# A change to a kernel

A Trainium2 kernel in Tile. Each change is traced through the code before it is run; then its result is given, and at the end why.

## The inputs

From the reference program:

~~~python
D_MODEL = 1024
BATCH = 1
SEQ = 1024
DEPTH = 1
N_MIXERS = 3
RMS_EPS = 1e-6
BLOCK = 128
NEG = -1e30
SWA_HEAD_DIM = 64
SWA_HEADS = D_MODEL // SWA_HEAD_DIM
SWA_KV_HEADS = SWA_HEADS // 8
SWA_GROUP = SWA_HEADS // SWA_KV_HEADS
WINDOW = 128
SB_HEAD_DIM = 64
SB_HEADS = D_MODEL // SB_HEAD_DIM
RET_QK_DIM = 256
RET_HEADS = D_MODEL // RET_QK_DIM
RET_V_DIM = 2 * RET_QK_DIM
D_FF = 4 * D_MODEL
N_A = len(range(0, DEPTH, N_MIXERS))
N_B = len(range(1, DEPTH, N_MIXERS))
N_C = len(range(2, DEPTH, N_MIXERS))
kernel_name = "hybrid_swa_stickbreak_retnet_trunk"
_drawn_inputs = setup_inputs
def setup_inputs(seed: int = 0) -> dict:
    key = jax.random.key(seed)
    ks = jax.random.split(key, 16)
    def dense(k, shape):
        return jax.random.normal(k, shape, jnp.float32) * (shape[-2] ** -0.5)
    def gain(k, shape):
        return 1.0 + 0.02 * jax.random.normal(k, shape, jnp.float32)
    swa_qkv_dim = (SWA_HEADS + 2 * SWA_KV_HEADS) * SWA_HEAD_DIM
    ret_in_dim = 2 * RET_HEADS * RET_QK_DIM + 2 * RET_HEADS * RET_V_DIM
    return {
        "x": jax.random.normal(ks[0], (BATCH, SEQ, D_MODEL), jnp.float32),
        "attn_norm": gain(ks[1], (DEPTH, D_MODEL)),
        "mlp_norm": gain(ks[2], (DEPTH, D_MODEL)),
        "final_norm": gain(ks[3], (D_MODEL,)),
        "swa_w_qkv": dense(ks[4], (N_A, D_MODEL, swa_qkv_dim)),
        "swa_sinks": 0.5 * jax.random.normal(ks[5], (N_A, SWA_HEADS), jnp.float32),
        "swa_w_o": dense(ks[6], (N_A, SWA_HEADS * SWA_HEAD_DIM, D_MODEL)),
        "sb_w_qkv": dense(ks[7], (N_B, D_MODEL, 3 * SB_HEADS * SB_HEAD_DIM)),
        "sb_w_o": dense(ks[8], (N_B, SB_HEADS * SB_HEAD_DIM, D_MODEL)),
        "ret_w_in": dense(ks[9], (N_C, D_MODEL, ret_in_dim)),
        "ret_w_o": dense(ks[10], (N_C, RET_HEADS * RET_V_DIM, D_MODEL)),
        "mlp_w_up": dense(ks[11], (DEPTH, D_MODEL, D_FF)),
        "mlp_w_down": dense(ks[12], (DEPTH, D_FF, D_MODEL)),
    }
def setup_inputs(seed=0):
    import zlib
    import numpy as np
    out = dict(_drawn_inputs(seed))
    spreads = {}
    factors = {'attn_norm': 5.903, 'mlp_norm': 8.462, 'final_norm': 26.979, 'swa_sinks': 82.082}
    for name, (base, spread) in spreads.items():
        noise = np.random.default_rng([zlib.crc32(name.encode()), seed]).standard_normal(out[name].shape)
        drawn = base * np.exp(spread * noise) if base else spread * noise
        out[name] = __import__('jax').numpy.asarray(drawn.astype(out[name].dtype))
    for name, factor in factors.items():
        out[name] = (out[name] * factor).astype(out[name].dtype)
    return out
~~~

## The kernel

This version passes the check below. Parts that the changes do not touch are left out, as marked.

~~~python
import numpy as np
import concourse.bass as bass
import concourse.tile as tile
from concourse import mybir
F32 = mybir.dt.float32
F32R = mybir.dt.float32r
I32 = mybir.dt.int32
AF = mybir.ActivationFunctionType
ALU = mybir.AluOpType
AX = mybir.AxisListType
PSUM = bass.MemoryType.PSUM
P = 128
T = 1024
DM = 1024
KT = DM // P
H = 16
HD = 64
NB = T // P
DFF = 4096
NG = DFF // (2 * P)
EPS = 1e-6
WARM = 9
Q0 = 4
RATE = 5.05
SCALE = HD ** -0.5
class Ordered:
    def __init__(self, tc, engine):
        self.tc, self.engine, self.ordered, self.prev = tc, engine, False, None
    def __getattr__(self, name):
        method = getattr(self.engine, name)
        def emit(*args, **kw):
            ins = method(*args, **kw)
            if self.ordered and self.prev is not None:
                self.tc.add_manual_dep(
                    ins.ins, self.prev,
                    mybir.DependencyInfo(mybir.DependencyClass.NoSync, mybir.DependencyReason.DATA), reason="order")
            self.prev = ins.ins.name if self.ordered else None
            return ins
        return emit
class Item:
    def __init__(self, first, second):
        self.steps = [first, second] if first else [second]
    def run(self):
        while self.steps:
            self.steps.pop(0)()
def trunk(tc, xT, gains, wqkv, wo, wup, wdn, bias_d, sinks_d, ident_d, mask_d, outT):
    nc = tc.nc
    v, s, g, pe = (Ordered(tc, e) for e in (nc.vector, nc.scalar, nc.gpsimd, nc.tensor))
    const = tc.alloc_tile_pool(name="const", bufs=1)
    big = tc.alloc_tile_pool(name="big", bufs=1)
    pmm = tc.alloc_tile_pool(name="pmm", bufs=2, space=PSUM)
    def atile(dt, name):
        return big.tile([P, 1024], dt, tag="A", name=name, bufs=16)
    def qtile(dt, name):
        return big.tile([P, 1024], dt, tag="Q", name=name, bufs=8)
    def otile(dt, name):
        return big.tile([P, 1024], dt, tag="O", name=name, bufs=6)
    def wtile(dt, name):
        return big.tile([P, 1024], dt, tag="W", name=name, bufs=6)
    def rtile(name):
        return big.tile([P, 1024], F32, tag="R", name=name, bufs=3)
    def mmtile(name):
        return pmm.tile([P, 512], F32, tag="mm", name=name)
    ident = const.tile([P, P], F32, name="ident")
    ones = const.tile([P, P], F32, name="ones")
    mask = const.tile([P, P], I32, name="mask")
    gn = const.tile([P, 3, KT], F32, name="gn")
    sinks = const.tile([P, KT, 4], F32, name="sinks")
    rq = const.tile([P, NB], F32, name="rq")
    eps = const.tile([P, 1], F32, name="eps")
    v.memset(ones, 1.0)
    v.memset(eps, EPS)
    def mm(out, lhsT, rhs, start, stop, **kw):
        pe.matmul(out, lhsT=lhsT, rhs=rhs, start=start, stop=stop, **kw)
    def tr(out, in_):
        pe.transpose(out, in_, ident)
    def wsplit(raw, hi, lo, sl):
        s.copy(hi[:, sl], raw[:, sl])
        v.tensor_tensor(lo[:, sl], raw[:, sl], hi[:, sl].bitcast(F32), op=ALU.subtract)
    def wload(src, alloc, name):
        raw = rtile(f"{name}_r")
        nc.sync.dma_start(raw, src)
        hi = alloc(F32R, f"{name}_h")
        lo = alloc(F32R, f"{name}_l")
        wsplit(raw, hi, lo, slice(0, 1024))
        return hi, lo
    def mm3(ps, w, x, sl, first, last):
        wh, wl = w
        xh, xl = x
        mm(ps, wh, xh[:, sl], first, False)
        mm(ps, wh, xl[:, sl], False, False)
        mm(ps, wl, xh[:, sl], False, last)
    def wsl(w, i):
        return w[0][:, i * P:(i + 1) * P], w[1][:, i * P:(i + 1) * P]
    def colsum(ps, sq, n, first, last):
        for b in range(n):
            mm(ps[:, b:b + 1], sq[:, b * P:(b + 1) * P], ones[:, 0:1], first and b == 0, last and b == n - 1,
               skip_group_check=True)
    def rstd(ps, n, name):
        st = const.tile([P, 4, NB], F32, tag="st", name=f"{name}_st", bufs=3)
        var, y0, b_, y = (st[:, i, 0:n] for i in range(4))
        s.activation(y, ps[:, 0:n], AF.Sqrt, bias=eps, scale=1.0 / DM)
        v.tensor_scalar(var, ps[:, 0:n], 1.0 / DM, EPS, op0=ALU.mult, op1=ALU.add)
        v.reciprocal(y0, y)
        v.tensor_tensor(b_, y0, y0, op=ALU.mult)
        v.scalar_tensor_tensor(b_, b_, -0.5, var, op0=ALU.mult, op1=ALU.mult)
        v.scalar_tensor_tensor(y, b_, 1.5, y0, op0=ALU.add, op1=ALU.mult)
        return y
    def diag(rn, b0, n, dg):
        v.tensor_tensor(dg[:, 0:n * P].rearrange("p (b c) -> p b c", b=n), ident.unsqueeze(1).to_broadcast([P, n, P]),
                        rn[:, b0:b0 + n].unsqueeze(2).to_broadcast([P, n, P]), op=ALU.mult)
    def bcast(n, ps, dg):
        mm(ps[:, 0:n * P], ones, dg[:, 0:n * P], True, True)
    att = tc.alloc_tile_pool(name="att", bufs=1)
    patt = tc.alloc_tile_pool(name="patt", bufs=1, space=PSUM)
    pe.ordered = True
    s.activation(rq, ones[:, 0:NB], AF.Square)
    warm = patt.tile([P, 512], F32, tag="pt", name="warm")
    for i in range(WARM):
        mm(warm[:, 0:P], ones, ones, True, True)
    def small(tag, name):
        return patt.tile([P, 512], F32, tag=tag, name=name)
    xg = []
    psk = patt.tile([P, 4, 256], F32, tag="S", name="psk", bufs=2)
    psv = patt.tile([P, 4, 256], F32, tag="S", name="psv", bufs=2)
# ... lines 126 to 128 left out
    HALVES = (slice(0, 512), slice(512, 1024))
    wkv = [(rtile(f"{n}_r"), wtile(F32R, f"{n}_h"), wtile(F32R, f"{n}_l")) for n in ("wk", "wv")]
    def kvpart(i, sl):
        raw, hi, lo = wkv[i]
        nc.sync.dma_start(raw[:, sl], wqkv[8 + i][:, sl])
        wsplit(raw, hi, lo, sl)
    xr = [qtile(F32, f"xr{k}") for k in range(KT)]
    sqs = {0: ssq}
    def squares(k):
        if k:
            sqs[k] = big.tile([P, 1024], F32, tag="PP", name=f"sq{k}", bufs=4)
        s.activation(sqs[k], xr[k], AF.Square)
        if 0 < k < 5:
            g.tensor_tensor(ssq, ssq, sqs[k], op=ALU.add)
        if k > 5:
            v.tensor_tensor(sqs[5], sqs[5], sqs[k], op=ALU.add)
        if k == KT - 1:
            v.tensor_tensor(ssq, ssq, sqs[5], op=ALU.add)
# ... lines 147 to 149 left out
        xh = atile(F32R, f"xh{k}")
        xl = atile(F32R, f"xl{k}")
        for sl in HALVES if k == 0 else (slice(0, 1024),):
# ... lines 153 to 159 left out
        for ka, sl in ((1, slice(256, 512)), (2, slice(512, 1024))):
# ... lines 161 to 175 left out
        for ps, w in ((psk, wkv[0]), (psv, wkv[1])):
# ... lines 177 to 181 left out
    qst, o_t, live, wts = {}, {}, {}, {}
# ... lines 183 to 185 left out
    jobs = [("q", m) for m in range(KT)] + [("o", mp) for mp in range(4)]
    def item(queue, first, second):
        it = Item(first, second)
        queue.append(it)
        return it
    def misc(n, any_=True):
        while later:
            it = later.pop(0)
            if it.steps:
                it.steps.pop(0)()
        while n and (evq or (any_ and prq)):
            it = (evq or prq).pop(0)
            if it.steps:
                it.steps.pop(0)()
                later.append(it)
                n -= 1
    def flush(items):
        for it in items:
            it.run()
    def prepare(j):
        if j >= len(jobs) or j in wts:
            return
        kind, m = jobs[j]
        raw = rtile(f"w{j}_r")
        nc.sync.dma_start(raw, wqkv[m] if kind == "q" else wo[0, m])
        hi, lo = wtile(F32R, f"w{j}_h"), wtile(F32R, f"w{j}_l")
        wts[j] = (hi, lo, [item(
            prq, lambda sl=sl: s.copy(hi[:, sl], raw[:, sl]),
            lambda sl=sl: v.tensor_tensor(lo[:, sl], raw[:, sl], hi[:, sl].bitcast(F32), op=ALU.subtract))
            for sl in HALVES])
# ... lines 216 to 249 left out
                    def hi_part(ps=ps, sl=sl, a=a, b=b):
                        s.copy(a[0:64, sl], ps[0:64])
                        s.copy(b[64:128, sl], ps[64:128])
                    def lo_part(ps=ps, sl=sl, a=a, b=b):
                        v.tensor_tensor(a[64:128, sl], ps[0:64], a[0:64, sl].bitcast(F32), op=ALU.subtract)
                        v.tensor_tensor(b[0:64, sl], ps[64:128], b[64:128, sl].bitcast(F32), op=ALU.subtract)
# ... lines 256 to 263 left out
    def fill(n):
        for _ in range(n):
            if next(filler, 0) == 0:
                return False
        return True
    def u_sinks(u):
        pr, b = divmod(u, 4)
        if b == 0:
            bias = att.tile([P, 2, P], F32, tag="bias", name=f"bias{pr}", bufs=2)
            nc.sync.dma_start(bias, bias_d[pr])
            live["bias", pr] = bias
        t = att.tile([P, 4, P + 1], F32, tag="t", name=f"t{u}", bufs=4)
        sm = att.tile([P, 3, 4], F32, tag="sm", name=f"sm{u}", bufs=4)
        live["t", u], live["sm", u] = t, sm
        g.tensor_copy(t[:, :, P:P + 1], sinks[:, pr].unsqueeze(2))
        if b == 0:
            g.memset(t[:, 0:2, 0:P], -1e30)
    def u_scores(u):
        pr, b = divmod(u, 4)
        kg = pr // 4
        S = patt.tile([P, 4, 256], F32, tag="S", name=f"S{u}", bufs=2)
# ... lines 285 to 295 left out
    def u_take(u):
        b = u % 4
        S, tm = live["S", u], live["t", u][:, :, 0:P]
        if b:
            s.copy(tm, S[:, :, 0:P])
            v.copy_predicated(tm, mask_b, S[:, :, P:2 * P])
        else:
            s.copy(tm[:, 2:4], S[:, 2:4, 0:P])
            v.copy_predicated(tm[:, 0:2], mask_b[:, 0:2], S[:, 0:2, 0:P])
            v.copy_predicated(tm[:, 2:4], mask_b[:, 2:4], S[:, 2:4, P:2 * P])
    def u_bias(u):
        pr, b = divmod(u, 4)
        tm = live["t", u][:, :, 0:P]
        for bl in range(2):
            n = 2 * b + bl
            v.scalar_tensor_tensor(tm[:, 2 * bl:2 * bl + 2], tm[:, 2 * bl:2 * bl + 2], rq[:, n:n + 1],
                                   live["bias", pr], op0=ALU.mult, op1=ALU.add)
    def u_max(u):
        v.tensor_reduce(live["sm", u][:, 0], live["t", u], axis=AX.X, op=ALU.max, negate=True)
    def u_exp(u, slots):
        t, sm = live["t", u], live["sm", u]
        for i in slots:
            s.activation(t[:, i], t[:, i], AF.Exp, bias=sm[:, 0, i:i + 1], accum_out=sm[:, 1, i:i + 1])
    def u_norm(u):
        tm, sm = live["t", u][:, :, 0:P], live["sm", u]
        v.reciprocal(sm[:, 2], sm[:, 1])
        g.tensor_tensor(tm, tm, sm[:, 2].unsqueeze(2).to_broadcast([P, 4, P]), op=ALU.mult)
    def u_transpose(u):
        t = live["t", u]
        pt = patt.tile([P, 512], F32, tag="pt", name=f"pt{u}")
        for i in range(4):
            tr(pt[:, i * P:(i + 1) * P], t[:, i, 0:P])
        live["pt", u] = pt
    def u_split(u):
        pt = live["pt", u]
        hl = att.tile([P, 2, 512], F32R, tag="hl", name=f"hl{u}", bufs=2)
        live["hl", u] = hl
        s.copy(hl[:, 0], pt)
        v.tensor_tensor(hl[:, 1], pt, hl[:, 0].bitcast(F32), op=ALU.subtract)
    def u_masks(u):
        hl = live["hl", u]
        cp = []
        for nm_, co, op_ in (("cur", 1, ALU.is_ge), ("prv", -1, ALU.is_gt)):
            m_ = big.tile([P, 1024], F32R, tag="PP", name=f"{nm_}{u}", bufs=4).rearrange("p (a c) -> p a c", a=2)
            g.affine_select(out=m_.rearrange("p a (h q) -> p (a h) q", h=4),
                            in_=hl.bitcast(F32).rearrange("p a (h q) -> p (a h) q", h=4),
                            pattern=[[0, 8], [co, P]], compare_op=op_, fill=0.0,
                            base=0, channel_multiplier=-co)
            cp.append(m_)
        live["cp", u] = cp
    def u_values(u):
# ... lines 347 to 349 left out
        pv = patt.tile([P, 2, 2, P], F32, tag="pv", name=f"pv{u}")
# ... lines 351 to 360 left out
    def u_low(u):
        pv = live["pv", u]
        c = att.tile([P, 256], F32, tag="c", name=f"c{u}", bufs=2).rearrange("p (a q) -> p a q", a=2)
        live["c", u] = c
        s.copy(c[0:64], pv[64:128, :, 0])
        s.copy(c[64:128], pv[0:64, :, 1])
    def u_sum(u):
        pv, c = live["pv", u], live["c", u]
        for hd in range(2):
            rows = slice(hd * 64, hd * 64 + 64)
            v.tensor_tensor(c[rows], pv[rows, :, hd], c[rows], op=ALU.add)
    def u_high(u):
        pr, b = divmod(u, 4)
        if b == 0:
            alloc = otile if pr < 3 else ktile if pr == 3 else wtile if pr == 4 else atile
            o_t[pr] = (alloc(F32R, f"oh{pr}"), alloc(F32R, f"ol{pr}"))
        s.copy(o_t[pr][0][:, b * 256:b * 256 + 256], live["c", u].rearrange("p a q -> p (a q)"))
    def u_rest(u):
        pr, b = divmod(u, 4)
        hi, lo = (x[:, b * 256:b * 256 + 256] for x in o_t[pr])
        v.tensor_tensor(lo, live["c", u].rearrange("p a q -> p (a q)"), hi.bitcast(F32), op=ALU.subtract)
    def ktile(dt, name):
        return big.tile([P, 1024], dt, tag="K", name=name, bufs=4)
    prepare(0)
    prepare(1)
    misc(4)
    dg1 = [otile(F32, f"dg1_{hf}") for hf in range(2)]
    for hf in range(2):
        diag(rn, hf * 4, 4, dg1[hf])
    v.tensor_scalar(rq, rn, SCALE, None, op0=ALU.mult)
    kf, vT = otile(F32, "kf"), otile(F32, "vT")
    s.copy(vT, psv)
    fill(Q0)
    for hf in range(2):
        ps = small(("pv", "pt")[hf], f"n1_{hf}")
        bcast(4, ps, dg1[hf])
        s.copy(rbc[:, HALVES[hf]], ps)
        v.tensor_tensor(kf[:, HALVES[hf]], psk[:, HALVES[hf]], rbc[:, HALVES[hf]], op=ALU.mult)
    def kprep(kg, queue):
        kh = big.tile([P, 1024], F32R, tag="K", name=f"kh{kg}", bufs=4)
        kl = big.tile([P, 1024], F32R, tag="K", name=f"kl{kg}", bufs=4)
        src = slice(kg * 64, kg * 64 + 64)
        oth = slice(64 - kg * 64, 128 - kg * 64)
        def one(sl):
            s.copy(kh[src, sl], kf[src, sl])
            s.copy(kh[oth, sl], kh[src, sl].bitcast(F32))
        def two(sl):
            v.tensor_tensor(kl[src, sl], kf[src, sl], kh[src, sl].bitcast(F32), op=ALU.subtract)
            v.tensor_copy(kl[oth, sl], kl[src, sl].bitcast(F32))
        KH.append(kh)
        KL.append(kl)
        return [item(queue, lambda sl=sl: one(sl), lambda sl=sl: two(sl)) for sl in HALVES]
    def vprep(n):
        ps = small(("pt", "pv")[n % 2], f"vt{n}")
        tr(ps[:, 0:P], vT[:, n * P:(n + 1) * P])
        vv = att.tile([P, 2, 2, 64], F32R, name=f"vv{n}")
        pv_ = ps[:, 0:P].rearrange("p (g d) -> p g d", g=2)
        s.activation(vv[:, :, 0], pv_, AF.Copy, scale=rn[:, n:n + 1])
        v.scalar_tensor_tensor(vv[:, :, 1], pv_, rn[:, n:n + 1], vv[:, :, 0].bitcast(F32),
                               op0=ALU.mult, op1=ALU.subtract)
        VV.append(vv)
    flush(kprep(0, []))
    fill(8 - Q0)
# ... lines 424 to 427 left out
    NU = 4 * KT
# ... lines 429 to 431 left out
    for e in (v, s, g):
        e.ordered = True
    due = 0.0
    for i in range(-2, NU + 2):
        n3 = [0, 0, 0]
        for x in range(3):
            due += RATE / 3
            n3[x] = int(due)
            due -= n3[x]
        on = lambda u: 0 <= u < NU
        if on(i + 2):
            u_scores(i + 2)
        if on(i - 2):
            u_sum(i - 2)
        if on(i + 1):
            u_exp(i + 1, (0, 1))
        misc(1, False)
        fill(n3[0])
        if on(i + 2):
# ... lines 451 to 469 left out
        fill(n3[1])
        misc(1 + (len(prq) > 2))
        if on(i - 1):
            u_values(i - 1)
            u_low(i - 1)
        misc(1, False)
        fill(n3[2])
        if on(i + 3) and i + 3 > 2:
            u_sinks(i + 3)
    while fill(1):
        misc(1)
    misc(100)
    for e in (v, s, g):
        e.ordered = False
    patt.release()
    att.release()
    mlp = tc.alloc_tile_pool(name="mlp", bufs=1)
    dram = tc.alloc_tile_pool(name="dram", bufs=1, space=bass.MemoryType.DRAM)
    pml = tc.alloc_tile_pool(name="pml", bufs=1, space=PSUM)
    BANKS = {"X": 3, "Z": 1, "Y": 2}
    def bank(tag, name):
        if tag == "mm":
            return mmtile(name)
        return pml.tile([P, 512], F32, tag=tag, name=name, bufs=BANKS[tag])
    def pptile(dt, name):
        return big.tile([P, 1024], dt, tag="PP", name=name, bufs=4)
    def two(tile_):
        return tile_.rearrange("p (a c) -> p a c", a=2)
    def temp(name):
        return mlp.tile([P, 2, 512], F32, tag="t4", name=name, bufs=6)
    def sqtile(name):
        return mlp.tile([P, 512], F32, tag="sq", name=name, bufs=4)
    def split1(src, alloc, name):
        t = two(alloc(F32R, name))
        s.copy(t[:, 0], src)
        v.tensor_tensor(t[:, 1], src, t[:, 0].bitcast(F32), op=ALU.subtract)
        return t[:, 0], t[:, 1]
    def split2(src, alloc, name):
        hi, lo = two(alloc(F32R, f"{name}_h")), two(alloc(F32R, f"{name}_l"))
        s.copy(hi, src)
        v.tensor_tensor(lo, src, hi.bitcast(F32), op=ALU.subtract)
        return [(hi[:, i], lo[:, i]) for i in range(2)]
    def mm3b(ps, w, x, c, first, last):
        (wh, wl), (xh, xl) = w, x
        c = slice(c * P, c * P + P)
        mm(ps, wh[:, c], xh, first, False, skip_group_check=True)
        mm(ps, wh[:, c], xl, False, False, skip_group_check=True)
        mm(ps, wl[:, c], xh, False, last, skip_group_check=True)
    hd = dram.tile([KT, P, T], F32, name="hd")
    hid = dram.tile([7, NG // 2, P, 2, 512], F32, name="hid")
    stat = {}
    def stat_sum(hf):
        ps = bank("Y", f"n2s{hf}")
        parts = stat.pop(("sq", hf))
        for i, sq in enumerate(parts):
            colsum(ps, sq, 4, i == 0, i == len(parts) - 1)
        rn2 = rstd(ps, 4, f"n2_{hf}")
        dg = sqtile(f"dg2_{hf}")
        diag(rn2, 0, 4, dg)
        stat["dg", hf] = dg
    def stat_bcast(hf):
        ps = bank("Y", f"n2b{hf}")
        bcast(4, ps, stat.pop(("dg", hf)))
        return ps
    def square(m, hf):
        sl = HALVES[hf]
        sq = sqtile(f"sq2_{m}_{hf}")
        s.activation(sq, h[m][:, sl], AF.Square)
        parts = stat.setdefault(("sq", hf), [])
        if m in (0, 6, 7):
            parts.append(sq)
        else:
            (g if m < 5 else v).tensor_tensor(parts[0], parts[0], sq, op=ALU.add)
    x1, XP = [], {}
    def norm_first(rb):
        for i in range(4):
            xt = temp(f"x1_{i}")
            for e in range(2):
                m = 2 * i + e
                v.scalar_tensor_tensor(xt[:, e], h[m][:, HALVES[0]], gn[:, 1, m:m + 1], rb, op0=ALU.mult, op1=ALU.mult)
            x1.append(xt)
            XP["b11", i], XP["b21", i] = split2(xt, qtile, f"xb{i}")
    def norm_second(rb):
        xtile = [lambda dt, n: atile(dt, n)] * 16 + [lambda dt, n: ktile(dt, n)] * 4
        def alloc(dt, name):
            return xtile.pop(0)(dt, name)
        tt = {}
        for i in range(4):
            xt, ta = temp(f"x2_{i}"), temp(f"ta{i}")
            for e in range(2):
                m = 2 * i + e
                v.scalar_tensor_tensor(xt[:, e], h[m][:, HALVES[1]], gn[:, 1, m:m + 1], rb, op0=ALU.mult, op1=ALU.mult)
                nc.sync.dma_start(hd[m], h[m])
            v.tensor_tensor(ta[:, 1], xt[:, 0], x1[i][:, 0], op=ALU.subtract)
            v.tensor_tensor(ta[:, 0], xt[:, 1], ta[:, 1], op=ALU.subtract)
            XP["t2", i], XP["t1", i] = split2(ta, alloc, f"xt{i}")
            XP["b22", i] = split1(xt[:, 1], alloc, f"xc{i}")
            g.tensor_tensor(x1[i][:, 0], ta[:, 0], x1[i][:, 0], op=ALU.subtract)
            g.tensor_tensor(x1[i][:, 1], x1[i][:, 1], ta[:, 0], op=ALU.subtract)
            tt[i] = x1[i]
            XP["t3", i], XP["t4", i] = split2(tt[i], alloc, f"xu{i}")
    def ring():
        tags, n = [wtile] * 6 + [otile] * 6, [0]
        def alloc(dt, name):
            n[0] += 1
            return tags[(n[0] - 1) % 12](dt, name)
        return alloc
    walloc = ring()
    WU = {}
    def up_first(p, alloc):
        raw = two(rtile(f"wu{p}a"))
        nc.sync.dma_start(raw, wup[p, 0])
        WU["a11", p], WU["a12", p] = split2(raw, alloc, f"wa{p}")
        return raw
    def up_rest(p, raw=None):
        if raw is None:
            raw = two(rtile(f"wu{p}c"))
            nc.sync.dma_start(raw, wup[p, 0])
        rw = two(rtile(f"wu{p}b"))
        nc.sync.dma_start(rw, wup[p, 1])
        sa, sb = temp(f"sa{p}"), temp(f"sb{p}")
        g.tensor_tensor(sb[:, 0], raw[:, 0], rw[:, 0], op=ALU.subtract)
        g.tensor_tensor(sa[:, 0], rw[:, 1], sb[:, 0], op=ALU.subtract)
        g.tensor_tensor(sa[:, 1], rw[:, 0], rw[:, 1], op=ALU.add)
        WU["s2", p], WU["s1", p] = split2(sa, walloc, f"ws{p}")
        g.tensor_tensor(sb[:, 1], raw[:, 1], sa[:, 0], op=ALU.subtract)
        WU["a22", p] = split1(rw[:, 1], walloc, f"wb{p}")
        WU["s3", p], WU["s4", p] = split2(sb, walloc, f"wt{p}")
    PS, OUT = {}, {}
    TERM = {1: ("a11", "b11"), 2: ("a12", "b21"), 3: ("s4", "b22"), 4: ("a22", "t4"),
            5: ("s1", "t1"), 6: ("s2", "t2"), 7: ("s3", "t3")}
    def relu2(out, a):
        v.scalar_tensor_tensor(out, a, 0.0, a, op0=ALU.max, op1=ALU.mult)
    def up_product(n, p):
        wn, xn = TERM[n]
        key = {1: "X", 6: "X", 7: "X", 4: "X", 2: "Z", 5: "Y", 3: "Y"}[n]
        first, last = n in (1, 2, 5), n in (4, 2, 3)
        if first:
            PS[key, p] = bank(key, f"u{key}{p}")
        ps = PS[key, p]
        for i in range(4):
            mm3b(ps, WU[wn, p], XP[xn, i], i, first and i == 0, last and i == 3)
        if n == 1:
            OUT["a", p] = two(pptile(F32, f"oa{p}"))
        elif n == 6:
            OUT["b", p] = temp(f"ob{p}")
        elif n == 7:
            OUT["d", p] = temp(f"od{p}")
        elif n == 4:
            OUT["c", p] = temp(f"oc{p}")
        c11, c22 = OUT["a", p][:, 0], OUT["a", p][:, 1]
        def store(i, ap):
            nc.sync.dma_start(hid[i - 1, p // 2][:, p % 2], ap)
        if n == 1:
            s.copy(c11, ps)
        elif n == 2:
            v.tensor_tensor(c11, ps, c11, op=ALU.add)
            relu2(c11, c11)
            store(2, c11)
        elif n == 6:
            s.copy(OUT["b", p][:, 0], ps)
        elif n == 7:
            d1 = OUT["d", p][:, 0]
            s.copy(c22, ps)
            v.tensor_tensor(c22, PS["Y", p], c22, op=ALU.add)
            relu2(c22, c22)
            store(5, c22)
            v.tensor_tensor(d1, c11, c22, op=ALU.add)
            store(1, d1)
        elif n == 4:
            c21, d4 = OUT["c", p][:, 0], OUT["c", p][:, 1]
            s.activation(c21, ps, AF.Relu)
            s.activation(c21, c21, AF.Square)
            v.tensor_tensor(d4, c21, c11, op=ALU.subtract)
            store(4, d4)
            g.tensor_tensor(c21, c21, c22, op=ALU.add)
            store(7, c21)
        elif n == 3:
            c12, d6 = OUT["b", p][:, 0], OUT["b", p][:, 1]
            v.tensor_tensor(c12, ps, c12, op=ALU.add)
            relu2(c12, c12)
            v.tensor_tensor(d6, c11, c12, op=ALU.add)
            store(6, d6)
            g.tensor_tensor(c12, c12, c22, op=ALU.subtract)
            store(3, c12)
    early = [lambda dt, n: otile(dt, n)] * 6
    def ealloc(dt, name):
        return early.pop(0)(dt, name)
    woa = [wtile] * 4 + [pptile] * 4
    def wo_load(mp):
        return wload(wo[1, mp], lambda dt, n: woa.pop(0)(dt, n), f"wo1_{mp}")
    ws = [wo_load(mp) for mp in range(4)]
    for p in range(3):
        up_first(p, ealloc)
    rb = None
    for hf in range(2):
        for m in range(KT):
            ps = mmtile(f"o1_{m}_{hf}")
            for kk in range(4):
                mm3(ps, wsl(ws[m // 2], (m % 2) * 4 + kk), o_t[4 + kk], HALVES[hf], kk == 0, kk == 3)
            v.tensor_tensor(h[m][:, HALVES[hf]], ps, h[m][:, HALVES[hf]], op=ALU.add)
            square(m, hf)
            if hf == 1 and m == 1:
                stat_sum(0)
            if hf == 1 and m == 3:
                norm_first(stat_bcast(0))
    up_product(1, 0)
    stat_sum(1)
    up_product(2, 0)
    up_product(1, 1)
    rb = stat_bcast(1)
    norm_second(rb)
    up_rest(0)
    up_product(2, 1)
    up_product(1, 2)
    up_product(2, 2)
    order = [(6, 0), (5, 0), (7, 0), (6, 1), (4, 0), (3, 0), (5, 1), (7, 1), (6, 2), (4, 1), (3, 1), (5, 2), (7, 2)]
    for p in range(2, NG):
        nxt = p + 1
        if p > 2:
            order += [(6, p), (5, p), (7, p)]
        order += ([(1, nxt)] if nxt < NG else []) + [(4, p)] + ([(2, nxt)] if nxt < NG else []) + [(3, p)]
    up_rest(1)
    for n, p in order:
        if n == 6 and p == 1:
            up_rest(2)
        if (n == 6 and p > 1):
            if p + 1 < NG:
                up_rest(p + 1, up_first(p + 1, walloc))
        up_product(n, p)
    A11, A12, A21, A22 = range(4)
    DOWN = {1: (A11, A22, ALU.add), 4: (A22, None, None), 5: (A11, A12, ALU.add), 7: (A12, A22, ALU.subtract),
            2: (A21, A22, ALU.add), 3: (A11, None, None), 6: (A21, A11, ALU.subtract)}
    INTO = {1: ((0, 0, 1), (1, 1, 1)), 4: ((0, 0, 1), (1, 0, 1)), 5: ((0, 0, -1), (0, 1, 1)), 7: ((0, 0, 1),),
            2: ((1, 0, 1), (1, 1, -1)), 3: ((0, 1, 1), (1, 1, 1)), 6: ((1, 1, 1),)}
    SEQ = (1, 4, 5, 7, 2, 3, 6)
    h = []
    for m in range(KT):
        hm = atile(F32, f"hr{m}")
        nc.sync.dma_start(hm, hd[m])
        h.append(hm)
    def operands(n, gg, alloc):
        a, b, op = DOWN[n]
        xr_ = two(ktile(F32, f"hr{n}_{gg}"))
        nc.sync.dma_start(xr_, hid[n - 1, gg])
        wr = two(rtile(f"wd{n}_{gg}"))
        nc.sync.dma_start(wr, wdn[a, gg])
        if op is not None:
            w2 = two(pptile(F32, f"we{n}_{gg}"))
            nc.sync.dma_start(w2, wdn[b, gg])
            wr_, wr = wr, temp(f"wf{n}_{gg}")
            g.tensor_tensor(wr[:, 0], wr_[:, 0], w2[:, 0], op=op)
            g.tensor_tensor(wr[:, 1], wr_[:, 1], w2[:, 1], op=op)
        return split2(wr, alloc, f"dw{n}_{gg}"), split2(xr_, alloc, f"dx{n}_{gg}")
    fin = {}
    def sumsq(key, parts, hf, cols, eng):
        for m in parts:
            if key not in fin:
                fin[key] = sqtile(f"ssq3{key}")[:, 0:cols.stop - cols.start]
                s.activation(fin[key], h[m][:, cols], AF.Square)
            else:
                sq = sqtile(f"sq3_{key}_{m}")[:, 0:cols.stop - cols.start]
                s.activation(sq, h[m][:, cols], AF.Square)
                eng.tensor_tensor(fin[key], fin[key], sq, op=ALU.add)
    def finish(t0, t1, sums, tags):
        sl, n = slice(t0, t1), t1 - t0
        nb = n // P
        ps_s = bank(tags[0], f"n3_{t0}")
        for i, sq in enumerate(sums):
            colsum(ps_s, sq, nb, i == 0, i == len(sums) - 1)
        rn3 = rstd(ps_s, nb, f"n3_{t0}")
        yield
        dg = sqtile(f"dg{t0}")
        end = t1 == T
        out = [temp(f"out{t0}_{i}") for i in range(4)]
        oms = [out[m // 2][:, m % 2, 0:n] for m in range(KT)]
        for m in range(KT):
            s.activation(oms[m], h[m][:, sl], AF.Copy, scale=gn[:, 2, m:m + 1])
        diag(rn3, 0, nb, dg)
        ps = bank(tags[1], f"n3b_{t0}")
        bcast(nb, ps, dg)
        if end:
            rb3 = ps[:, 0:n]
        else:
            rb3 = sqtile(f"rb{t0}")[:, 0:n]
            s.copy(rb3, ps[:, 0:n])
        yield
        for m in range(KT):
            (v if end else g).tensor_tensor(oms[m], oms[m], rb3, op=ALU.mult)
            if m % 2:
                nc.sync.dma_start(outT[:, m - 1:m + 1, sl], out[m // 2][:, :, 0:n])
    def evac(n, ps4, c0, c1):
        for mp, ps in enumerate(ps4):
            for mb, hf, sign in INTO[n]:
                m = 2 * mp + mb
                dst = h[m][:, hf * 512 + c0:hf * 512 + c1]
                if sign > 0:
                    v.tensor_tensor(dst, ps, dst, op=ALU.add)
                else:
                    v.tensor_tensor(dst, dst, ps, op=ALU.subtract)
    def step(ps4, w, x, g_, order_):
        for mp in order_:
            mm3b(ps4[mp], w, x, mp, g_ == 0, g_ == NG - 1)
    for k, n in enumerate(SEQ[:-1]):
        tags = ("X", "X", "X", "Z") if k % 2 == 0 else ("Y", "Y", "mm", "mm")
        ps4 = [bank(t, f"d{n}_{mp}") for mp, t in enumerate(tags)]
        for gg in range(NG // 2):
            wv_, xv_ = operands(n, gg, walloc)
            for e in range(2):
                step(ps4, wv_[e], xv_[e], 2 * gg + e, range(4))
        evac(n, ps4, 0, 512)
    sumsq("a", range(KT), 0, HALVES[0], g)
    sumsq("b", range(0, KT, 2), 1, HALVES[1], g)
    n = SEQ[-1]
    keep = []
    last_tags = [wtile] * 6 + [otile] * 6 + [qtile] * 8 + [atile] * 8 + [pptile, pptile, ktile, ktile]
    banks = [bank("X", f"d{n}_{i}") for i in range(3)] + [bank("Z", f"d{n}_3")]
    ps_q = [[banks[2 * q + mp // 2][:, (mp % 2) * 256:(mp % 2) * 256 + 256] for mp in range(4)] for q in range(2)]
    def lalloc(dt, name):
        return last_tags.pop(0)(dt, name)
    todo = [finish(0, 512, [fin["a"]], ("Y", "Y"))]
    def mmq(q, e_w, e_x, g_, mp):
        (wh, wl), (xh, xl) = e_w, e_x
        c, tq = slice(mp * P, mp * P + P), slice(q * 256, q * 256 + 256)
        first, last = g_ == 0 and mp % 2 == 0, g_ == NG - 1
        ps = ps_q[q][mp]
        mm(ps, wh[:, c], xh[:, tq], first, False, skip_group_check=True)
        mm(ps, wh[:, c], xl[:, tq], False, False, skip_group_check=True)
        mm(ps, wl[:, c], xh[:, tq], False, last, skip_group_check=True)
    for gg in range(NG // 2):
        wv_, xv_ = operands(n, gg, lalloc)
        for e in range(2):
            keep.append((wv_[e], xv_[e]))
            for mp in range(4):
                mmq(0, wv_[e], xv_[e], 2 * gg + e, mp)
        if gg in (2, 4, 6):
            next(todo[0], None)
    q0 = slice(512, 768)
    evac(n, ps_q[0], 0, 256)
    sumsq("c", (1, 3, 5, 7), 1, q0, v)
    todo = [finish(512, 768, [fin["b"][:, 0:256], fin["c"]], ("Y", "Y"))]
    sq7 = []
    for mp in (0, 1, 2, 3):
        for g_ in range(NG):
            w_, x_ = keep[g_]
            if mp % 2 == 0:
                mmq(1, w_, x_, g_, mp)
            else:
                (wh, wl), (xh, xl) = w_, x_
                c, tq = slice(mp * P, mp * P + P), slice(256, 512)
                ps = ps_q[1][mp]
                mm(ps, wh[:, c], xh[:, tq], False, False, skip_group_check=True)
                mm(ps, wh[:, c], xl[:, tq], False, False, skip_group_check=True)
                mm(ps, wl[:, c], xh[:, tq], False, g_ == NG - 1, skip_group_check=True)
        if mp < 3:
            next(todo[0], None)
        dst = h[2 * mp + 1][:, 768:1024]
        v.tensor_tensor(dst, ps_q[1][mp], dst, op=ALU.add)
        if mp < 3:
            sumsq("d", (2 * mp + 1,), 1, slice(768, 1024), v)
        else:
            sq = sqtile("sq3_last")[:, 0:256]
            s.activation(sq, dst, AF.Square)
    for _ in finish(768, 1024, [fin["b"][:, 256:512], fin["d"], sq], ("mm", "mm")):
        pass
    pml.release()
    dram.release()
    mlp.release()
    pmm.release()
    big.release()
    const.release()
def kernel(**inputs):
# ... lines 842 to 845 left out
    arrays = {
        "xT": x.T.reshape(KT, P, T).transpose(1, 0, 2),
        "gains": np.stack([a["attn_norm"][0], a["mlp_norm"][0], a["final_norm"]]).reshape(3, KT, P).transpose(2, 0, 1),
        "wqkv": a["swa_w_qkv"][0].reshape(KT, P, 10, P).transpose(2, 1, 0, 3).reshape(10, P, 1024),
        "wo": a["swa_w_o"][0].reshape(2, 4, P, 4, 2, P).transpose(0, 3, 2, 4, 1, 5).reshape(2, 4, P, 1024),
        "wup": a["mlp_w_up"][0].reshape(4, 2, P, NG, 2, P).transpose(3, 4, 2, 1, 0, 5).reshape(NG, 2, P, 2, 512),
        "wdn": a["mlp_w_down"][0].reshape(NG // 2, 2, 2, P, 4, 2, P).transpose(5, 2, 0, 3, 1, 4, 6).reshape(
            4, NG // 2, P, 2, 512),
        "sinks": np.broadcast_to(a["swa_sinks"][0].reshape(1, KT, 1, 2), (P, KT, 2, 2)).reshape(P, KT, 4),
    }
    idx = np.arange(P)
    dist = idx[:, None] - idx[None, :]
    dist = np.where(dist >= 0, dist, dist + P).astype(np.float32)
    slopes = np.exp2(np.float32(-8.0) * np.arange(1, H + 1, dtype=np.float32) / np.float32(H))
    bias = -slopes[:, None, None] * dist
    arrays["bias"] = bias.reshape(KT, 2, P, P).transpose(0, 2, 1, 3)
    arrays["ident"] = np.eye(P, dtype=np.float32)
    arrays["mask"] = (idx[None, :] <= idx[:, None]).astype(np.int32)
    arrays = {n: np.ascontiguousarray(x) for n, x in arrays.items()}
    nc = _bacc.Bacc("TRN2", target_bir_lowering=False, num_devices=1, dynamic_dma_scratch_size=1024)
    d = {n: nc.dram_tensor(n, x.shape, mybir.dt.from_np(x.dtype), kind="ExternalInput").ap() for n, x in arrays.items()}
    out = nc.dram_tensor("outT", (P, KT, T), F32, kind="ExternalOutput").ap()
# ... lines 868 to 870 left out
    r = _run(nc, [arrays], core_ids=[0])
    return np.ascontiguousarray(r.results[0]["outT"].transpose(2, 1, 0).reshape(1, T, DM))
~~~

## The check

Each version is built for the chip and then run in the instruction-level simulator with its race detector on. The run must end, and the outputs must be finite and agree with the reference within bounds. A version can fail by a data race, a semaphore race, a deadlock, NaN or inf, wrong values, a read of memory that it has not written, or a refusal by the build. The simulator fills memory that was never written with NaN and refuses most reads of bytes that still belong to an earlier tile. Tile gives a tile its slot at its first write; tiles of one tag take their slots in the order in which the code first writes them, while other ready work may be reordered; a deadlock over slots is found when the kernel is built.

## Change 1, to the kernel above

~~~diff
--- before.py
+++ after.py
@@ -515,8 +515,8 @@
         mm(ps, wh[:, c], xh, first, False, skip_group_check=True)
         mm(ps, wh[:, c], xl, False, False, skip_group_check=True)
         mm(ps, wl[:, c], xh, False, last, skip_group_check=True)
-    hd = dram.tile([KT, P, T], F32, name="hd")
-    hid = dram.tile([7, NG // 2, P, 2, 512], F32, name="hid")
+    hd = [dram.tile([P, T], F32, name=f"hd{m}") for m in range(KT)]
+    hid = [[dram.tile([P, 2, 512], F32, name=f"hid{i}_{gg}") for gg in range(NG // 2)] for i in range(7)]
     stat = {}
     def stat_sum(hf):
         ps = bank("Y", f"n2s{hf}")
@@ -541,33 +541,34 @@
         else:
             (g if m < 5 else v).tensor_tensor(parts[0], parts[0], sq, op=ALU.add)
     x1, XP = [], {}
-    def norm_first(rb):
-        for i in range(4):
-            xt = temp(f"x1_{i}")
-            for e in range(2):
-                m = 2 * i + e
-                v.scalar_tensor_tensor(xt[:, e], h[m][:, HALVES[0]], gn[:, 1, m:m + 1], rb, op0=ALU.mult, op1=ALU.mult)
-            x1.append(xt)
-            XP["b11", i], XP["b21", i] = split2(xt, qtile, f"xb{i}")
-    def norm_second(rb):
-        xtile = [lambda dt, n: atile(dt, n)] * 16 + [lambda dt, n: ktile(dt, n)] * 4
-        def alloc(dt, name):
-            return xtile.pop(0)(dt, name)
-        tt = {}
-        for i in range(4):
-            xt, ta = temp(f"x2_{i}"), temp(f"ta{i}")
-            for e in range(2):
-                m = 2 * i + e
-                v.scalar_tensor_tensor(xt[:, e], h[m][:, HALVES[1]], gn[:, 1, m:m + 1], rb, op0=ALU.mult, op1=ALU.mult)
-                nc.sync.dma_start(hd[m], h[m])
-            v.tensor_tensor(ta[:, 1], xt[:, 0], x1[i][:, 0], op=ALU.subtract)
-            v.tensor_tensor(ta[:, 0], xt[:, 1], ta[:, 1], op=ALU.subtract)
-            XP["t2", i], XP["t1", i] = split2(ta, alloc, f"xt{i}")
-            XP["b22", i] = split1(xt[:, 1], alloc, f"xc{i}")
-            g.tensor_tensor(x1[i][:, 0], ta[:, 0], x1[i][:, 0], op=ALU.subtract)
-            g.tensor_tensor(x1[i][:, 1], x1[i][:, 1], ta[:, 0], op=ALU.subtract)
-            tt[i] = x1[i]
-            XP["t3", i], XP["t4", i] = split2(tt[i], alloc, f"xu{i}")
+    def norm_first(i, rb):
+        xt = temp(f"x1_{i}")
+        for e in range(2):
+            m = 2 * i + e
+            v.scalar_tensor_tensor(xt[:, e], h[m][:, HALVES[0]], gn[:, 1, m:m + 1], rb, op0=ALU.mult, op1=ALU.mult)
+        x1.append(xt)
+        XP["b11", i], XP["b21", i] = split2(xt, qtile, f"xb{i}")
+    xslots = [atile] * 16 + [ktile] * 4
+    def xalloc(dt, name):
+        return xslots.pop(0)(dt, name)
+    def norm_second(i, rb):
+        xt, ta = temp(f"x2_{i}"), temp(f"ta{i}")
+        for e in range(2):
+            m = 2 * i + e
+            stt = v.scalar_tensor_tensor(xt[:, e], h[m][:, HALVES[1]], gn[:, 1, m:m + 1], rb,
+                                         op0=ALU.mult, op1=ALU.mult)
+        for m in (2 * i, 2 * i + 1):
+            d = nc.sync.dma_start(hd[m], h[m])
+            tc.add_manual_dep(d.ins, stt.ins.name, mybir.DependencyInfo(
+                mybir.DependencyClass.Sync, mybir.DependencyReason.DATA), reason="order")
+        v.tensor_tensor(ta[:, 1], xt[:, 0], x1[i][:, 0], op=ALU.subtract)
+        v.tensor_tensor(ta[:, 0], xt[:, 1], ta[:, 1], op=ALU.subtract)
+        XP["t2", i], XP["t1", i] = split2(ta, xalloc, f"xt{i}")
+        g.tensor_tensor(x1[i][:, 0], ta[:, 0], x1[i][:, 0], op=ALU.subtract)
+        g.tensor_tensor(x1[i][:, 1], x1[i][:, 1], ta[:, 0], op=ALU.subtract)
+        XP["b22", i] = split1(xt[:, 1], xalloc, f"xc{i}")
+    def norm_third(i):
+        XP["t3", i], XP["t4", i] = split2(x1[i], xalloc, f"xu{i}")
     def ring():
         tags, n = [wtile] * 6 + [otile] * 6, [0]
         def alloc(dt, name):
@@ -581,18 +582,22 @@
         nc.sync.dma_start(raw, wup[p, 0])
         WU["a11", p], WU["a12", p] = split2(raw, alloc, f"wa{p}")
         return raw
-    def up_rest(p, raw=None):
+    SUM = {}
+    def up_sums(p, raw, alloc):
         if raw is None:
             raw = two(rtile(f"wu{p}c"))
             nc.sync.dma_start(raw, wup[p, 0])
         rw = two(rtile(f"wu{p}b"))
         nc.sync.dma_start(rw, wup[p, 1])
-        sa, sb = temp(f"sa{p}"), temp(f"sb{p}")
+        sa, sb = alloc(f"sa{p}"), alloc(f"sb{p}")
         g.tensor_tensor(sb[:, 0], raw[:, 0], rw[:, 0], op=ALU.subtract)
         g.tensor_tensor(sa[:, 0], rw[:, 1], sb[:, 0], op=ALU.subtract)
         g.tensor_tensor(sa[:, 1], rw[:, 0], rw[:, 1], op=ALU.add)
+        g.tensor_tensor(sb[:, 1], raw[:, 1], sa[:, 0], op=ALU.subtract)
+        SUM[p] = rw, sa, sb
+    def up_splits(p):
+        rw, sa, sb = SUM.pop(p)
         WU["s2", p], WU["s1", p] = split2(sa, walloc, f"ws{p}")
-        g.tensor_tensor(sb[:, 1], raw[:, 1], sa[:, 0], op=ALU.subtract)
         WU["a22", p] = split1(rw[:, 1], walloc, f"wb{p}")
         WU["s3", p], WU["s4", p] = split2(sb, walloc, f"wt{p}")
     PS, OUT = {}, {}
@@ -605,7 +610,7 @@
         key = {1: "X", 6: "X", 7: "X", 4: "X", 2: "Z", 5: "Y", 3: "Y"}[n]
         first, last = n in (1, 2, 5), n in (4, 2, 3)
         if first:
-            PS[key, p] = bank(key, f"u{key}{p}")
+            PS[key, p] = bank("mm" if n == 1 and p == 3 else key, f"u{key}{p}")
         ps = PS[key, p]
         for i in range(4):
             mm3b(ps, WU[wn, p], XP[xn, i], i, first and i == 0, last and i == 3)
@@ -619,7 +624,7 @@
             OUT["c", p] = temp(f"oc{p}")
         c11, c22 = OUT["a", p][:, 0], OUT["a", p][:, 1]
         def store(i, ap):
-            nc.sync.dma_start(hid[i - 1, p // 2][:, p % 2], ap)
+            nc.sync.dma_start(hid[i - 1][p // 2][:, p % 2], ap)
         if n == 1:
             s.copy(c11, ps)
         elif n == 2:
@@ -652,19 +657,21 @@
             store(6, d6)
             g.tensor_tensor(c12, c12, c22, op=ALU.subtract)
             store(3, c12)
-    early = [lambda dt, n: otile(dt, n)] * 6
     def ealloc(dt, name):
-        return early.pop(0)(dt, name)
+        return otile(dt, name)
     woa = [wtile] * 4 + [pptile] * 4
     def wo_load(mp):
         return wload(wo[1, mp], lambda dt, n: woa.pop(0)(dt, n), f"wo1_{mp}")
     ws = [wo_load(mp) for mp in range(4)]
     for p in range(3):
         up_first(p, ealloc)
+    for p in range(2):
+        up_sums(p, None, lambda name: two(ktile(F32, name)))
+    obanks = ["mm", "X", "mm", "X", "X"]
     rb = None
     for hf in range(2):
         for m in range(KT):
-            ps = mmtile(f"o1_{m}_{hf}")
+            ps = bank(obanks[(hf * KT + m) % 5], f"o1_{m}_{hf}")
             for kk in range(4):
                 mm3(ps, wsl(ws[m // 2], (m % 2) * 4 + kk), o_t[4 + kk], HALVES[hf], kk == 0, kk == 3)
             v.tensor_tensor(h[m][:, HALVES[hf]], ps, h[m][:, HALVES[hf]], op=ALU.add)
@@ -672,57 +679,67 @@
             if hf == 1 and m == 1:
                 stat_sum(0)
             if hf == 1 and m == 3:
-                norm_first(stat_bcast(0))
+                rb = stat_bcast(0)
+            if hf == 1 and m > 3:
+                norm_first(m - 4, rb)
+    EARLY = 4
     up_product(1, 0)
     stat_sum(1)
     up_product(2, 0)
+    up_splits(0)
     up_product(1, 1)
     rb = stat_bcast(1)
-    norm_second(rb)
-    up_rest(0)
+    for i in range(4):
+        norm_second(i, rb)
     up_product(2, 1)
     up_product(1, 2)
     up_product(2, 2)
-    order = [(6, 0), (5, 0), (7, 0), (6, 1), (4, 0), (3, 0), (5, 1), (7, 1), (6, 2), (4, 1), (3, 1), (5, 2), (7, 2)]
-    for p in range(2, NG):
+    for p in range(3, EARLY):
+        up_first(p, ealloc)
+        up_product(1, p)
+        up_product(2, p)
+    for i in range(4):
+        norm_third(i)
+    up_splits(1)
+    order = [(6, 0), (5, 0), (6, 1), (5, 1), (7, 0), (6, 2), (4, 0), (3, 0)]
+    for p in range(1, EARLY):
+        order += [(7, p)] + ([(5, p + 1)] if p + 1 < EARLY else [(1, EARLY)]) + [(4, p)]
+        order += [(3, p)] if p + 1 < EARLY else [(2, EARLY), (3, p)]
+        if p + 2 < EARLY:
+            order.insert(len(order) - 2, (6, p + 2))
+    for p in range(EARLY, NG):
         nxt = p + 1
-        if p > 2:
-            order += [(6, p), (5, p), (7, p)]
+        order += [(6, p), (5, p), (7, p)]
         order += ([(1, nxt)] if nxt < NG else []) + [(4, p)] + ([(2, nxt)] if nxt < NG else []) + [(3, p)]
-    up_rest(1)
+    ready = 2
     for n, p in order:
-        if n == 6 and p == 1:
-            up_rest(2)
-        if (n == 6 and p > 1):
-            if p + 1 < NG:
-                up_rest(p + 1, up_first(p + 1, walloc))
+        if n == 6 and p >= 1:
+            while ready <= min(p + 1, NG - 1):
+                raw = up_first(ready, walloc) if ready >= EARLY else None
+                up_sums(ready, raw, temp)
+                up_splits(ready)
+                ready += 1
         up_product(n, p)
     A11, A12, A21, A22 = range(4)
     DOWN = {1: (A11, A22, ALU.add), 4: (A22, None, None), 5: (A11, A12, ALU.add), 7: (A12, A22, ALU.subtract),
             2: (A21, A22, ALU.add), 3: (A11, None, None), 6: (A21, A11, ALU.subtract)}
     INTO = {1: ((0, 0, 1), (1, 1, 1)), 4: ((0, 0, 1), (1, 0, 1)), 5: ((0, 0, -1), (0, 1, 1)), 7: ((0, 0, 1),),
             2: ((1, 0, 1), (1, 1, -1)), 3: ((0, 1, 1), (1, 1, 1)), 6: ((1, 1, 1),)}
-    SEQ = (1, 4, 5, 7, 2, 3, 6)
-    h = []
-    for m in range(KT):
-        hm = atile(F32, f"hr{m}")
-        nc.sync.dma_start(hm, hd[m])
-        h.append(hm)
+    SEQ = (4, 1, 5, 7, 2, 3, 6)
     def operands(n, gg, alloc):
         a, b, op = DOWN[n]
-        xr_ = two(ktile(F32, f"hr{n}_{gg}"))
-        nc.sync.dma_start(xr_, hid[n - 1, gg])
+        xr_ = two((qtile if n == SEQ[0] else ktile)(F32, f"hr{n}_{gg}"))
+        nc.sync.dma_start(xr_, hid[n - 1][gg])
         wr = two(rtile(f"wd{n}_{gg}"))
         nc.sync.dma_start(wr, wdn[a, gg])
         if op is not None:
             w2 = two(pptile(F32, f"we{n}_{gg}"))
             nc.sync.dma_start(w2, wdn[b, gg])
             wr_, wr = wr, temp(f"wf{n}_{gg}")
-            g.tensor_tensor(wr[:, 0], wr_[:, 0], w2[:, 0], op=op)
-            g.tensor_tensor(wr[:, 1], wr_[:, 1], w2[:, 1], op=op)
+            v.tensor_tensor(wr, wr_, w2, op=op)
         return split2(wr, alloc, f"dw{n}_{gg}"), split2(xr_, alloc, f"dx{n}_{gg}")
     fin = {}
-    def sumsq(key, parts, hf, cols, eng):
+    def sumsq(key, parts, cols, eng):
         for m in parts:
             if key not in fin:
                 fin[key] = sqtile(f"ssq3{key}")[:, 0:cols.stop - cols.start]
@@ -738,26 +755,19 @@
         for i, sq in enumerate(sums):
             colsum(ps_s, sq, nb, i == 0, i == len(sums) - 1)
         rn3 = rstd(ps_s, nb, f"n3_{t0}")
+        dg = sqtile(f"dg{t0}")
+        diag(rn3, 0, nb, dg)
         yield
-        dg = sqtile(f"dg{t0}")
-        end = t1 == T
-        out = [temp(f"out{t0}_{i}") for i in range(4)]
-        oms = [out[m // 2][:, m % 2, 0:n] for m in range(KT)]
-        for m in range(KT):
-            s.activation(oms[m], h[m][:, sl], AF.Copy, scale=gn[:, 2, m:m + 1])
-        diag(rn3, 0, nb, dg)
         ps = bank(tags[1], f"n3b_{t0}")
         bcast(nb, ps, dg)
-        if end:
-            rb3 = ps[:, 0:n]
-        else:
-            rb3 = sqtile(f"rb{t0}")[:, 0:n]
-            s.copy(rb3, ps[:, 0:n])
-        yield
-        for m in range(KT):
-            (v if end else g).tensor_tensor(oms[m], oms[m], rb3, op=ALU.mult)
-            if m % 2:
-                nc.sync.dma_start(outT[:, m - 1:m + 1, sl], out[m // 2][:, :, 0:n])
+        for mp in range(4):
+            yield
+            out = temp(f"out{t0}_{mp}")
+            for e in range(2):
+                m = 2 * mp + e
+                v.scalar_tensor_tensor(out[:, e, 0:n], h[m][:, sl], gn[:, 2, m:m + 1], ps[:, 0:n],
+                                       op0=ALU.mult, op1=ALU.mult)
+            nc.sync.dma_start(outT[:, 2 * mp:2 * mp + 2, sl], out[:, :, 0:n])
     def evac(n, ps4, c0, c1):
         for mp, ps in enumerate(ps4):
             for mb, hf, sign in INTO[n]:
@@ -777,61 +787,62 @@
             wv_, xv_ = operands(n, gg, walloc)
             for e in range(2):
                 step(ps4, wv_[e], xv_[e], 2 * gg + e, range(4))
+            if k == 5:
+                sumsq("a", (gg,), HALVES[0], g)
+        if k == 0:
+            h = []
+            for m in range(KT):
+                hm = atile(F32, f"hr{m}")
+                nc.sync.dma_start(hm, hd[m])
+                h.append(hm)
         evac(n, ps4, 0, 512)
-    sumsq("a", range(KT), 0, HALVES[0], g)
-    sumsq("b", range(0, KT, 2), 1, HALVES[1], g)
     n = SEQ[-1]
     keep = []
-    last_tags = [wtile] * 6 + [otile] * 6 + [qtile] * 8 + [atile] * 8 + [pptile, pptile, ktile, ktile]
+    last_tags = [qtile] * 8 + [atile] * 8 + [wtile] * 6 + [otile] * 6 + [pptile, pptile, ktile, ktile]
     banks = [bank("X", f"d{n}_{i}") for i in range(3)] + [bank("Z", f"d{n}_3")]
     ps_q = [[banks[2 * q + mp // 2][:, (mp % 2) * 256:(mp % 2) * 256 + 256] for mp in range(4)] for q in range(2)]
     def lalloc(dt, name):
         return last_tags.pop(0)(dt, name)
-    todo = [finish(0, 512, [fin["a"]], ("Y", "Y"))]
-    def mmq(q, e_w, e_x, g_, mp):
-        (wh, wl), (xh, xl) = e_w, e_x
+    def mmq(q, g_, mp, first):
+        (wh, wl), (xh, xl) = keep[g_]
         c, tq = slice(mp * P, mp * P + P), slice(q * 256, q * 256 + 256)
-        first, last = g_ == 0 and mp % 2 == 0, g_ == NG - 1
         ps = ps_q[q][mp]
         mm(ps, wh[:, c], xh[:, tq], first, False, skip_group_check=True)
         mm(ps, wh[:, c], xl[:, tq], False, False, skip_group_check=True)
-        mm(ps, wl[:, c], xh[:, tq], False, last, skip_group_check=True)
+        mm(ps, wl[:, c], xh[:, tq], False, g_ == NG - 1, skip_group_check=True)
+    fa = None
     for gg in range(NG // 2):
         wv_, xv_ = operands(n, gg, lalloc)
         for e in range(2):
             keep.append((wv_[e], xv_[e]))
             for mp in range(4):
-                mmq(0, wv_[e], xv_[e], 2 * gg + e, mp)
-        if gg in (2, 4, 6):
-            next(todo[0], None)
-    q0 = slice(512, 768)
+                mmq(0, 2 * gg + e, mp, 2 * gg + e == 0 and mp % 2 == 0)
+        if gg < 4:
+            sumsq("b", (2 * gg,), HALVES[1], g)
+        if gg == 4:
+            fa = finish(0, 512, [fin["a"]], ("Y", "Y"))
+        if gg >= 4 and gg % 2 == 0:
+            next(fa)
     evac(n, ps_q[0], 0, 256)
-    sumsq("c", (1, 3, 5, 7), 1, q0, v)
-    todo = [finish(512, 768, [fin["b"][:, 0:256], fin["c"]], ("Y", "Y"))]
-    sq7 = []
-    for mp in (0, 1, 2, 3):
+    sumsq("c", (1, 3, 5, 7), slice(512, 768), v)
+    fb = finish(512, 768, [fin["b"][:, 0:256], fin["c"]], ("mm", "mm"))
+    for mp in range(4):
         for g_ in range(NG):
-            w_, x_ = keep[g_]
-            if mp % 2 == 0:
-                mmq(1, w_, x_, g_, mp)
-            else:
-                (wh, wl), (xh, xl) = w_, x_
-                c, tq = slice(mp * P, mp * P + P), slice(256, 512)
-                ps = ps_q[1][mp]
-                mm(ps, wh[:, c], xh[:, tq], False, False, skip_group_check=True)
-                mm(ps, wh[:, c], xl[:, tq], False, False, skip_group_check=True)
-                mm(ps, wl[:, c], xh[:, tq], False, g_ == NG - 1, skip_group_check=True)
-        if mp < 3:
-            next(todo[0], None)
+            mmq(1, g_, mp, g_ == 0 and mp % 2 == 0)
+            if g_ in (5, 11):
+                next(fa, None)
+            if mp > 0 and g_ in (3, 13):
+                next(fb, None)
         dst = h[2 * mp + 1][:, 768:1024]
         v.tensor_tensor(dst, ps_q[1][mp], dst, op=ALU.add)
         if mp < 3:
-            sumsq("d", (2 * mp + 1,), 1, slice(768, 1024), v)
+            sumsq("d", (2 * mp + 1,), slice(768, 1024), v)
         else:
             sq = sqtile("sq3_last")[:, 0:256]
             s.activation(sq, dst, AF.Square)
-    for _ in finish(768, 1024, [fin["b"][:, 256:512], fin["d"], sq], ("mm", "mm")):
-        pass
+    for f in (fa, fb, finish(768, 1024, [fin["b"][:, 256:512], fin["d"], sq], ("Y", "Y"))):
+        for _ in f:
+            pass
     pml.release()
     dram.release()
     mlp.release()
~~~

### Trace

1. The hunks, in order.
- `hd` and `hid` become lists of DRAM tiles (8 and 56).
- The norms are cut per `i`. `norm_third` takes the last splits, `xslots` has 16 `A` then 4 `K`, and the `hd` stores get a manual dependency on `stt`.
- `up_rest` becomes `up_sums` and `up_splits`.
- Product 1 of p=3 uses an `mm` bank.
- `up_sums` 0 and 1 use `K` tiles, and the `o1` loop rotates over `mm` and `X`.
- `order` and `ready` are rewritten, with a fourth early p.
- `SEQ` starts with 4, its hidden tiles use `Q`, and `h` is reloaded after that product.
- `operands` adds on `v`.
- `finish`, `sumsq`, `mmq` and the tail are rearranged.

2. DRAM lists. `vv{n}` in `att` also has no tag, yet all eight are kept in `VV`, so a distinct name gives a distinct buffer. `store` writes `hid[i - 1][p // 2][:, p % 2]` and the read takes the whole [P, 2, 512]. Both halves are written, for p = 2gg and 2gg+1. `hd[m]` is written whole in `norm_second`.

3. Manual dependency. `Ordered` passes (later instruction, earlier name), and the new call passes `d.ins, stt.ins.name` likewise. The store follows an earlier `v` instruction, so no back edge arises. Both only read `h`.

4. `K` tag, 4 slots. `sa0, sb0, sa1, sb1` follow the key tiles and `oh3, ol3`, all last read in attention or in the filler, which is exhausted by `while fill(1)`. `xslots`: `norm_second` takes 3 each, 12 `A`. `norm_third` 0 and 1 take the last 4 `A`; 2 and 3 take `K`. `xu2` can use the slots of `sa0, sb0` after `up_splits(0)`. Does `xu3` deadlock? It needs `sa1, sb1`, whose readers in `up_splits(1)` stand later in the code. But `v`, `s` and `g` are unordered there, so those readers can be scheduled first if their own slots exist. They need one `W` and four `O`.

5. `W` and `O` before that point. `W` holds four `wo1` tiles and `oh4, ol4`, all dead after the `o1` loop. `up_splits(0)` takes ring 1 to 5 and `ws1_h` takes 6. `O` holds `wa0, wa1, wa2`; `wa3` replaces `wa0` after product (2,0). `up_splits(1)` needs four `O`, freed by (2,1) and (2,2). Those products read only `b11` and `b21`, not `norm_third`. The cycle suspected in step 4 has no closing edge.

6. The order list by hand: (6,0),(5,0),(6,1),(5,1),(7,0),(6,2),(4,0),(3,0),(7,1),(5,2),(6,3),(4,1),(3,1),(7,2),(5,3),(4,2),(3,2),(7,3),(1,4),(4,3),(2,4),(3,3), then p=4. Every 5, 6, 7, 4, 3 occurs once for p 0 to 3. `ready` runs 2 before (6,1), 3 before (6,2), 4 before (6,3), 5 before (6,4). So `a11` of 4 exists before (1,4).

7. PSUM. `X` holds p 0, 1, 2 and `mm` holds p 3. `uX4` at (1,4) finds `uX0` freed by (4,0). `Y`: (5,0),(5,1) fill two; (3,0) frees one for (5,2), (3,1) one for (5,3), before (5,4) both are free. `Z` is freed by each product 2's add. The pools still total 8 banks.

8. Ring at the tight places. Splits of 2: `ws2` take `wa3`'s `O` slots after (2,3). `wb2, wt2_h` take `ws0` after (5,0), and `wt2_l` takes `ws1_h` after (5,1). Neither product needs splits of 2. Splits of 3: `ws3_h` takes `wb0` after (4,0); `ws3_l, wb3` take `wt0` after (3,0); `wt3_h` takes `ws1_l`; `wt3_l` waits for (5,2). Splits of 4: `wa4_l` waits for (4,1), `ws4` for (3,1), `wb4, wt4_h` for (5,3), `wt4_l` for (4,2). All awaited products precede the first use, (1,4) or (6,4).

9. `t4`, 6 slots. At `oc0` the live tiles are `ob0, ob1, sa3, sb3, ob2, oc0`: six, with `od0` freed by its store and `sb2` after (5,1). Then (3,0) frees `ob0` and `sa3`. At `oc1`: `ob1, ob2, sa4, sb4, ob3, oc1`, again six, `sb3` having gone after (5,2). `sa4` frees after (3,1), which takes no new temp. Full, but it moves.

10. `R`, 3 slots: `wu0b` and `wu1b` are held before the splits, leaving one for `wu1c` and then `wu3a`. Later `wu3b, wu4a, wu4b` just fit. `PP`: `oa0..oa3` follow `wo1` 2 and 3; `oa4` follows (3,0).

11. `o1` loop and norms. `norm_first(m - 4, rb)` runs for m 4 to 7 and writes all `b11, b21` before `up_product(1, 0)`. `rb` stays in its `Y` bank; `n2s1` takes the other and `n2b1` follows. The definition of `h` lies in left-out lines (fill_steps); `norm_second` now asks for fewer `A` tiles in all than before.

12. Down part. `hr4_gg` in `Q` replaces `xb` tiles, last read in (2,15). The reload of `h` stands before `evac` of the first product, so the accumulator exists when read. Reordering 4 before 1 only changes the order of adds.

13. Early sums. `sumsq("a")` in k=5 reads half 0, while `INTO[3]` touches only half 1 and `INTO[6]` only odd m of half 1. Half 0 is final after `evac` of 2. `"b"` reads even m, half 1, after `evac(3)`. Both are final.

14. Tail. `last_tags` gives 8+8+6+6+4 = 32 = 8 × 4, and `h` plus eight kept tiles fill `A`. `fa` gets nexts at gg 4 and 6, then two in each of mp 0 and 1: finished. `fb` uses `mm`, freed by `evac(3)`; the last `finish` uses `Y`. `mmq` clears at mp 0 and 2 only; mp 1 and 3 find clear bits in their columns and overwrite, as the Trainium skill's PSUM page allows for disjoint columns. The `sq` tag peaks at four: `b`, `d`, `sq3_last`, and the slot for `dg768`.

15. New operands. `scalar_tensor_tensor` in `finish` has one PSUM tensor, `ps`, and `h` and `gn` in SBUF, within the one-PSUM-input rule of the PSUM page. Its product gain × h × rstd equals the old one. `v.tensor_tensor(wr, wr_, w2)` has matching [P, 2, 512] shapes.

16. Weighing. No fault was found. The riskiest new access is `xu3` in `K`, placed before the readers that free its slots. It closes because `e.ordered = False` holds and products (2,1) and (2,2) free the `O` tiles those readers need. What remains is a possible slot deadlock at build in a scheduler with full tags. The forecast is a pass.

Verdict before the run: it passes the check (chance of passing: 77 in 100).

### Result

The version passed the check. It also gave the right result on a Trainium2 chip.

## Why change 1 passed

A near version deadlocked:

~~~text
DeadlockException: Deadlock detected!
Tile uX3_3519 (needed by I-3520, InstMatmult from kernel.py::32) is waiting for a slot of tag 'X' of pool 'pml' (bufs=3); all of that tag's slots are held by uX0_3317, uX1_3381, uX2_3482.
Tile wb2_3655 (needed by I-3656, InstTensorCopy from kernel.py::32) is waiting for a slot of tag 'W' of pool 'big' (bufs=6); all of that tag's slots are held by wb0_3374, ws0_h_3370, ws0_l_3371, ws1_h_3603, wt0_h_3377, wt0_l_3378.
Tile wt1_h_3610 (needed by I-3612, InstTensorCopy from kernel.py::32) is waiting for a slot of tag 'O' of pool 'big' (bufs=6); all of that tag's slots are held by wa3_h_3515, wa3_l_3516, wa4_h_3552, wa4_l_3553, wb1_3607, ws1_l_3604.
[cut]
~~~

From that version to this one:

~~~diff
--- before.py
+++ after.py
@@ -611,5 +611,5 @@
         first, last = n in (1, 2, 5), n in (4, 2, 3)
         if first:
-            PS[key, p] = bank(key, f"u{key}{p}")
+            PS[key, p] = bank("mm" if n == 1 and p == 3 else key, f"u{key}{p}")
         ps = PS[key, p]
         for i in range(4):
@@ -683,5 +683,5 @@
             if hf == 1 and m > 3:
                 norm_first(m - 4, rb)
-    EARLY = 5
+    EARLY = 4
     up_product(1, 0)
     stat_sum(1)
~~~

The place most easily broken is `up_product(1, p)` for p = 3, which stands before any product 4. Products 6, 7 and 4 of a p accumulate into the bank product 1 opened, and `X` has 3 buffers. After p = 0, 1 and 2 all are held, and the first release is product (4, 0), later in `order`. `pe.ordered = True` is never reset, so PE cannot run (4, 0) first. `bank("mm" if n == 1 and p == 3 else key, ...)` puts the fourth accumulator in `mm`, idle after the `o1` loop. `uX4` is asked for at (1, 4), after (4, 0).

The near version lacks that line and has `EARLY = 5`. Its message says so: `uX3` waits for `X`, held by `uX0`, `uX1`, `uX2`. In `O`, `wa3` and `wa4` hold four of six slots and `ws1_l`, `wb1` the rest, so `wt1_h` waits. Their last readers, (2, 3) and (2, 4), stand on PE behind the blocked (1, 3), so this wait, like the `W` wait of `wb2`, likely follows from the stopped PE. `EARLY` matters for `X` too: with 5, (1, 4) would also stand before (4, 0) and ask for an `X` bank while `uX0`, `uX1` and `uX2` hold all three. With 4, (1, 4) comes after (4, 0), and only `wa3` is early in `O`.

The rule, from the message and the stated slot behaviour: when all of its tag's slots are held, a tile waits until a holder is released, and if the last readers of all those holders are ordered behind the waiter, that closes a cycle. Neither edit alone was run.

The trace in hindsight. The forecast was right. Step 7 decided it: `X` holds p 0, 1, 2, `mm` holds p 3, and `uX4` comes after (4, 0). Step 5 counted the `W` and `O` slots, one and four for `up_splits(1)`, and found them freed by products that PE can reach. Step 16 ranks `xu3` in `K` as riskiest, while the near version stopped on `X`, `W` and `O` in the printed part of its message. The run settles that doubt about `xu3`, and the full `t4`, `R` and ring counts of steps 8 to 10, for the build. Step 11 partly rested on left-out lines for `h`.

To carry over. When a software pipeline gets more early stages on an ordered engine, count for each pool tag the tiles opened before the first product that releases one, PSUM accumulators first, then the weight slots that the early stages keep.
